# A change to a kernel

A Trainium2 kernel in Tile. Each change is traced through the code before it is run; then its result is given, and at the end why.

## The inputs

From the reference program:

~~~python
D_MODEL = 2048
BATCH = 1
SEQ = 256
DEPTH = 1
HEAD_DIM = 64
ATTN_WIDTH = D_MODEL // 2
N_Q_HEADS = ATTN_WIDTH // HEAD_DIM
N_KV_HEADS = N_Q_HEADS // 4
GQA_GROUP = N_Q_HEADS // N_KV_HEADS
N_BRANCH = 3
CMP_LEN = 32
CMP_STRIDE = 16
CMP_OVERLAP = CMP_LEN // CMP_STRIDE
SLC_LEN = 64
SLC_TOPK = 16
WINDOW = 512
Q_BLOCK = 64
CONV_CHANNELS = D_MODEL - ATTN_WIDTH
CONV_TAPS = 31
D_MIX = ATTN_WIDTH + CONV_CHANNELS
D_FF = ((8 * D_MODEL // 3 + 255) // 256) * 256
FFN_CONV_TAPS = 3
N_BUCKETS = 32
MAX_DISTANCE = 128
NORM_EPS = 1e-6
NEG_INF = -1e30
Q_COLS = ATTN_WIDTH
KV_COLS = N_BRANCH * 2 * N_KV_HEADS * HEAD_DIM
GATE_COLS = N_BRANCH * N_Q_HEADS
CONV_IN_COLS = 2 * CONV_CHANNELS
IN_COLS = Q_COLS + KV_COLS + GATE_COLS + CONV_IN_COLS
CHUNK = 64
Q_BLOCK_2 = 128
EPS = 1e-6
NEG_INF_2 = -1e30
MLA_HEADS = 16
MLA_Q_RANK = 768
MLA_KV_RANK = 512
MLA_NOPE = 128
MLA_ROPE = 64
MLA_V = 128
MLA_QK = MLA_NOPE + MLA_ROPE
ROPE_THETA = 10000.0
DIFF_HEADS = 8
def setup_inputs(seed=0):
    out = dict(first_inputs(seed))
    for name, value in second_inputs(seed + 1).items():
        if name != "x":
            out[name + "_2"] = value
    return out
def setup_inputs(seed=0):
    import zlib
    import numpy as np
    out = dict(_drawn_inputs(seed))
    spreads = {}
    factors = {'mix_norm_g': 3.949,
     'conv_b': 4.287,
     'conv_ln_g': 4.081,
     'conv_ln_b': 8.0,
     'ffn_norm_g': 3.248,
     'ffn_conv_b': 6.289,
     'attn_norm_g_2': 3.416,
     'b_gate_2': 21.687,
     'q_norm_g_2': 8.0,
     'kv_norm_g_2': 8.0,
     'lambda_k2_2': 4.734,
     'diff_norm_g_2': 24.047,
     'ffn_norm_g_2': 11.922,
     'final_norm_g_2': 21.855}
    for name, (base, spread) in spreads.items():
        noise = np.random.default_rng([zlib.crc32(name.encode()), seed]).standard_normal(out[name].shape)
        drawn = base * np.exp(spread * noise) if base else spread * noise
        out[name] = __import__('jax').numpy.asarray(drawn.astype(out[name].dtype))
    for name, factor in factors.items():
        out[name] = (out[name] * factor).astype(out[name].dtype)
    return out
~~~

## The kernel

This version passes the check below. Parts that the changes do not touch are left out, as marked.

~~~python
import math
from collections import deque
import numpy as np
import concourse.bass as bass
import concourse.tile as tile
from concourse import mybir
from concourse.masks import make_identity
F32 = mybir.dt.float32
F32R = mybir.dt.float32r
AF = mybir.ActivationFunctionType
ALU = mybir.AluOpType
AX = mybir.AxisListType
PSUM = bass.MemoryType.PSUM
DRAM = bass.MemoryType.DRAM
P = 128
T = 256
D = 2048
KT = D // P
DFF = 5632
FT = DFF // P
NG = 4
EPS = 1e-6
BIG = 3.0e38
NU = 65
AHEAD = 3
NRAW = 4
ORDER = ["c0", "c1", "c2", "g", "cmp", "slc", "c3", "q0", "win", "q1", "oa", "oc", "ob"]
RATES = {"c1": {"conv": 1}, "win": {"attn": 0.25}, "q1": {"attn": 1}}
def host_constants():
    f = np.float32
    j = np.arange(384)
    d = 255 - j
    n = np.maximum(d, 0)
    nf = np.maximum(n, 1).astype(f)
    large = 16 + (np.log(nf / f(16)) / f(math.log(8.0)) * f(16)).astype(np.int32)
    bucket = np.where(n < 16, n, np.minimum(large, 31))
    oh = np.zeros((32, 384), f)
    oh[bucket, j] = 1.0
    oh[:, d < 0] = 0.0
    mrow = np.zeros((16, 384), f)
    mrow[:, d < 0] = -1e30
    inv = f(10000.0) ** (-np.arange(0, 64, 2, dtype=f) / f(64))
    ang = np.arange(T).astype(f)[None, :] * inv[:, None]
    cos, sin = np.cos(ang).astype(f), np.sin(ang).astype(f)
    cs = np.zeros((T, 2, 2, 32), f)
    cs[:, 0] = cos.T[:, None, :]
    cs[:, 1, 0], cs[:, 1, 1] = -sin.T, sin.T
    p = np.arange(P)[:, None]
    s = np.arange(T)[None, :]
    bad = (s // 64) > ((p + P) // 64)
    mm = np.zeros((P, 2, T), f)
    mm[:, 0] = np.where(bad, f(-1e30), f(0))
    mm[:, 1] = np.where(bad, f(1e33), np.abs(p + P - s).astype(f))
    late = (np.arange(P) >= 31).astype(f).reshape(P, 1)
    return {"c_oh": oh, "c_mrow": mrow, "c_cs": cs.reshape(T, 128),
            "c_mm": mm.reshape(P, 2 * T), "c_late": late}
class Pipe:
    def __init__(self):
        self.q = deque()
        self.later = []
    def push(self, *stages, ready=None):
        self.q.append((stages, ready))
    def busy(self):
        return bool(self.q) or any(self.later)
    def step(self):
        now = self.later.pop(0) if self.later else []
        if self.q and (self.q[0][1] is None or self.q[0][1]()):
            unit = self.q.popleft()[0]
            if unit[0]:
# ... lines 70 to 77 left out
    def drain(self):
        while self.busy():
            self.step()
class Acts:
    def __init__(self, pipe):
        self.d = {}
        self.pipe = pipe if callable(pipe) else lambda kt: pipe
    def get(self, kt):
        while kt not in self.d:
            assert self.pipe(kt).busy()
            self.pipe(kt).step()
        return self.d[kt]
    def put(self, kt, hi, lo):
        self.d[kt] = (hi, lo)
def body(tc, A, out, stop=None, dbg=None):
    nc = tc.nc
    pools = []
    def pool(**kw):
        cm = tc.tile_pool(**kw)
        p_ = cm.__enter__()
        pools.append(cm)
        return p_
# ... lines 100 to 109 left out
    def nm(s):
        cnt[0] += 1
        return f"{s}{cnt[0]}"
    def U(s="u", dt=F32):
        return big.tile([P, 512], dt, name=nm(s), tag="U", bufs=NU)
    def two(t):
        return t.rearrange("p (a b) -> p a b", a=2)
    def small(s="s"):
        return sml.tile([P, 16], F32, name=nm(s), tag="sm")
    def bank(s="bg"):
        return psB.tile([P, 512], F32, name=nm(s), tag="bg")
    def mm(o, l, r, start=False, stop=False):
        pe.matmul(o, l, r, start=start, stop=stop, skip_group_check=True)
    items = []
    class Item:
        __slots__ = ("loads", "n", "mm", "post", "before", "raw", "hi", "lo", "pre")
    def add(loads, n, mmf, post=None, before=None, pre=None):
        it = Item()
        it.loads, it.n, it.mm, it.post, it.before, it.pre = loads, n, mmf, post, before, pre
        it.raw = None
        items.append(it)
    def wsrc(w, k0, nk, c0, n):
        return w[k0 * P:(k0 + nk) * P, c0:c0 + n].rearrange("(k p) c -> p k c", p=P)
    def chunk_loads(w, k0, nk, parts):
        n = sum(m for _, m in parts)
        res, o = [], 0
        for c0, m in parts:
            def dst(raw, o=o, m=m):
                return raw[:, :nk * n].rearrange("p (k c) -> p k c", k=nk)[:, :, o:o + m]
            res.append((dst, wsrc(w, k0, nk, c0, m)))
            o += m
        return res
    def xst(acc, x, hi, lo, n, first, last, toks=(0, 1)):
        xh, xl = x
        for t in toks:
            o = acc[t][:, :n]
            l1, l2 = xh[:, t * P:(t + 1) * P], xl[:, t * P:(t + 1) * P]
            mm(o, l1, hi, start=first)
            mm(o, l1, lo)
            mm(o, l2, hi, stop=last)
    def group(w, c0, n, kts, X, post, nk=2, before=None, mode=xst, parts=None, tail=None):
        st = {}
        nch = len(kts) // nk
        cut = nch - tail[0] if tail else nch
        def half_chunk(j, half, hi, lo, **kw):
            h3 = hi[:, :nk * n].rearrange("p (k c) -> p k c", k=nk)
            l3 = lo[:, :nk * n].rearrange("p (k c) -> p k c", k=nk)
            for kk in range(half * nk // 2, (half + 1) * nk // 2):
                mode(st["acc"], X.get(kts[j * nk + kk]), h3[:, kk], l3[:, kk], n,
                     j == 0 and kk == 0, j == nch - 1 and kk == nk - 1, **kw)
        def mk(j):
            def f(hi, lo, half):
                if j == 0 and half == 0:
                    st["acc"] = [psA.tile([P, 512], F32, name=nm("acc"), tag="acc")
                                 for _ in range(2)]
                if j < cut:
                    half_chunk(j, half, hi, lo)
                    return
                half_chunk(j, half, hi, lo, toks=(0,))
                st[j, half] = hi, lo
                if j == nch - 1 and half == 1:
                    tail[1](st["acc"])
                    for i in range(cut, nch):
                        for h in range(2):
                            half_chunk(i, h, *st[i, h], toks=(1,))
            return f
        for j in range(nch):
            ld = chunk_loads(w, kts[j * nk], nk, parts or [(c0, n)])
            add(ld, nk * n, mk(j), post=(lambda: post(st["acc"])) if j == nch - 1 else None,
                before=before if j == 0 else None)
    pipes = []
    def pump():
        for p_ in list(reversed(pipes)):
            rate = p_[1]() if callable(p_[1]) else p_[1]
            if not p_[0].busy():
                continue
            p_[2] += rate
            while p_[2] >= 0.999:
                p_[2] -= 1
                p_[0].step()
    state = {"loaded": 0, "split": 0}
    def load_upto(m):
        while state["loaded"] < min(m, len(items)):
            it = items[state["loaded"]]
            if it.pre:
                it.pre()
            if it.raw is None:
                it.raw = strm.tile([P, 1024], F32, name=nm("raw"), tag="raw", bufs=NRAW)
                for dst, src in it.loads:
                    nc.sync.dma_start(dst(it.raw), src)
            state["loaded"] += 1
    def load_early(its):
        for it in its:
            it.raw = U("raw")
            for dst, src in it.loads:
                act.dma_start(dst(it.raw), src)
    def split_upto(m):
        while state["split"] < min(m, len(items)):
            it = items[state["split"]]
            load_upto(state["split"] + 1)
            it.hi = strm.tile([P, 1024], F32R, name=nm("hi"), tag="hi", bufs=AHEAD + 1)
            it.lo = strm.tile([P, 1024], F32R, name=nm("lo"), tag="lo", bufs=AHEAD + 1)
# ... lines 212 to 218 left out
    def run_items(a, b):
        for i in range(a, b):
            it = items[i]
            split_upto(i + 1 + AHEAD)
            if it.before:
                it.before()
            for half in range(2):
                it.mm(it.hi, it.lo, half)
                pump()
            if it.post:
                it.post()
    ident = keep.tile([P, P], F32, name="ident")
    make_identity(nc, ident)
    avg = keep.tile([P, P], F32, name="avg")
    pool_e.memset(avg, 1.0 / 1024)
    late = keep.tile([P, 1], F32, name="late")
    gates = keep.tile([P, 2, 48], F32, name="gates")
    kc = keep.tile([P, 4, 16], F32, name="kc")
    nlam = keep.tile([P, 1], F32, name="nlam")
    dg8 = keep.tile([P, 2], F32, name="dg8")
    rstd = keep.tile([P, 2], F32, name="rstd")
    rsq = keep.tile([P, 2], F32, name="rsq")
    rs1 = keep.tile([P, 2], F32, name="rs1")
    xs = [keep.tile([P, D], F32, name=f"xs{t}") for t in range(2)]
    cols = keep.tile([P, 736], F32, name="cols")
# ... lines 244 to 253 left out
    ]
    offs, first_col = {}, []
    o_ = 0
    for blk in rows:
        first_col.append(o_)
        for name, r0, n in blk:
            offs.setdefault(name, o_)
            o_ += n
    def col(name, i):
        c = offs[name] + i
        return cols[:, c:c + 1]
    def load_rows(bi, eng):
        v = U("rows")
        o = 0
        for name, r0, n in rows[bi]:
            a = A[name]
            eng.dma_start(v[o:o + n, :P], bass.AP(tensor=a.tensor, offset=a.offset + r0 * P,
                                                  ap=[[P, n], [1, P]]))
            o += n
        return bi, v, o
    def turn_rows(bi, v, n):
        b = bank("rowsT")
        pe.transpose(b[:, :n], v[:n, :P], ident[:n, :n])
        act.copy(cols[:, first_col[bi]:first_col[bi] + n], b[:, :n])
    def bcast_row(eng, dst, a, o, n):
        eng.dma_start(dst, bass.AP(tensor=a.tensor, offset=a.offset + o, ap=[[0, P], [1, n]]))
    def w2d(name):
        a = A[name]
        return a[0] if len(a.shape) == 3 else a
    urgent = Pipe()
    pipes.append([urgent, 0.5, 0.0])
    def newton_rstd(r, v, n):
        s = small("sq")
        act.sqrt(s[:, :n], v)
        dve.reciprocal(r, s[:, :n])
        t = small("nt")
        dve.tensor_tensor(t[:, :n], r, r, op=ALU.mult)
        dve.tensor_tensor(t[:, :n], t[:, :n], v, op=ALU.mult)
        dve.tensor_scalar(t[:, :n], t[:, :n], -0.5, 1.5, op0=ALU.mult, op1=ALU.add)
        dve.tensor_tensor(r, r, t[:, :n], op=ALU.mult)
    def mean_sq(ss, ng, n):
        v = small("ms")
        dve.tensor_reduce(v[:, :2], ss[:, :2 * ng].rearrange("p (t g) -> p t g", t=2),
                          axis=AX.X, op=ALU.add)
        dve.tensor_scalar(v[:, :2], v[:, :2], 1.0 / n, EPS, op0=ALU.mult, op1=ALU.add)
        return v
    def turn4(src, c0, c1=None):
        b = bank("tr")
        for kk, c in enumerate((c0, c0 + P if c1 is None else c1)):
            for t in range(2):
                pe.transpose(b[:, kk * T + t * P: kk * T + (t + 1) * P], src[t][:, c:c + P],
                             ident)
        return b
    def turn_split(X, kt, src, c0, gain=None):
        b = turn4(src, c0)
        hi, lo = U("xh", F32R), U("xl", F32R)
        h, l = two(hi), two(lo)
        if gain is None:
            act.copy(hi, b)
            dve.tensor_tensor(lo, b, hi.bitcast(F32), op=ALU.subtract)
        else:
            for kk in range(2):
                act.activation(h[:, kk], two(b)[:, kk], AF.Copy, scale=gain(kt + kk))
            for kk in range(2):
                dve.scalar_tensor_tensor(l[:, kk], two(b)[:, kk], gain(kt + kk),
                                         h[:, kk].bitcast(F32), op0=ALU.mult, op1=ALU.subtract)
        for kk in range(2):
            X.put(kt + kk, h[:, kk], l[:, kk])
    def turn_plain(dst, src, c0, c1=None):
        act.copy(dst, turn4(src, c0, c1))
    def split_into(X, kt, f32tile):
        hi, lo = U("sh", F32R), U("sl", F32R)
        act.copy(hi, f32tile)
        dve.tensor_tensor(lo, f32tile, hi.bitcast(F32), op=ALU.subtract)
        for kk in range(2):
            X.put(kt + kk, two(hi)[:, kk], two(lo)[:, kk])
    def take(acc, scale, s="e", n=512):
        res = []
        for t in range(2):
            u = U(s)
            act.activation(u[:, :n], acc[t][:, :n], AF.Copy, scale=scale[:, t:t + 1])
            res.append(u)
        return res
    def square_sum(src, n, acc):
        j = U("junk")
        act.activation(j[:, :n], src, AF.Square, accum_out=acc)
    def xsl(t, n):
        return xs[t][:, n * 512:(n + 1) * 512]
    def residual(n, ss):
        def post(acc):
            for t in range(2):
                dve.tensor_tensor(xsl(t, n), acc[t], xsl(t, n), op=ALU.add)
            if ss is not None:
                for t in range(2):
                    square_sum(xsl(t, n), 512, ss[:, t * NG + n:t * NG + n + 1])
        return post
    def turn_group(X, n, gain):
        for j in range(2):
            urgent.push(lambda j=j: turn_split(X, 4 * n + 2 * j, xs, n * 512 + j * T, gain))
    def finish_norm(ss):
        v = mean_sq(ss, NG, D)
        newton_rstd(rstd, v[:, :2], 2)
    def boundary(n, ss, X, gain):
        r = residual(n, ss)
        def post(acc):
            r(acc)
            turn_group(X, n, gain)
            if n == NG - 1:
                finish_norm(ss)
        return post
    x_in = A["x"][0]
    xT = Acts(urgent)
    ss1 = small("ss1")
    allk = list(range(KT))
    def load_x(a, n):
        for t in range(2):
            nc.sync.dma_start(xs[t][:, a:a + n], x_in[t * P:(t + 1) * P, a:a + n])
    def start_piece(j):
        turn_split(xT, 2 * j, xs, j * T, lambda kt: col("mix_norm_g", kt))
    v0 = load_rows(0, act)
    load_x(0, T)
    turn_rows(*v0)
    vs = [load_rows(bi, pool_e) for bi in (1, 2, 3)]
    pool_e.dma_start(late, A["c_late"])
    start_piece(0)
    w_in = w2d("w_in")
    us, ys = {}, {}
    conv, attn = Pipe(), Pipe()
    mixT = Acts(lambda kt: conv if kt >= 8 else attn)
    def conv_in(q):
        def post(acc):
            s, u = U("sig"), U("ut")
            uu = [two(u)[:, 0], two(u)[:, 1]]
            for t in range(2):
                act.activation(two(s)[:, t], acc[t][:, :T], AF.Sigmoid, scale=rstd[:, t:t + 1])
                dve.scalar_tensor_tensor(uu[t], acc[t][:, T:], rstd[:, t:t + 1], two(s)[:, t],
                                         op0=ALU.mult, op1=ALU.mult)
            def f():
                us[q], ys[q] = U("u"), U("y")
                turn_plain(us[q], uu, 0)
                for k in range(30, -1, -1):
                    conv.push(lambda k=k: conv_tap(q, k))
                if q == 3:
                    conv_norm()
            urgent.push(None)
            urgent.push(f)
        return post
    def conv_group(q, before=None):
        group(w_in, None, 512, allk, xT, conv_in(q), before=before,
              parts=[(3632 + q * T, T), (2608 + q * T, T)])
    def conv_tap(q, k):
        u2, y2 = two(us[q]), two(ys[q])
        for kk in range(2):
            f = 2 * q + kk
            w = col("conv_w", k * 8 + f)
            if k == 30:
                act.activation(y2[:, kk], u2[:, kk], AF.Identity, scale=w, bias=col("conv_b", f))
            else:
                s = 30 - k
                dve.scalar_tensor_tensor(y2[:, kk, s:], u2[:, kk, :T - s], w, y2[:, kk, s:],
                                         op0=ALU.mult, op1=ALU.add)
    def conv_norm():
        st = {}
        def mean():
            b = st["m"] = bank("mean")
            for f in range(8):
                mm(b[:, :T], avg, two(ys[f // 2])[:, f % 2], start=f == 0, stop=f == 7)
        def center(q):
            mb = st["m"][:, :T].unsqueeze(1).broadcast_to([P, 2, T])
            dve.tensor_tensor(two(ys[q]), two(ys[q]), mb, op=ALU.subtract)
            s = st[q] = U("sqc")
            act.activation(s, ys[q], AF.Square)
        def var():
            b = st["v"] = bank("var")
            for f in range(8):
                mm(b[:, :T], avg, two(st[f // 2])[:, f % 2], start=f == 0, stop=f == 7)
        half_gb = keep.tile([P, 16], F32, name="half_gb")
        def rs():
            c = offs["conv_ln_g"]
            dve.tensor_scalar(half_gb, cols[:, c:c + 16], 0.5, None, op0=ALU.mult)
            b = st.pop("v")
            v, s = U("v"), U("sd")
            dve.tensor_scalar(v[:, :T], b[:, :T], EPS, None, op0=ALU.add)
            act.sqrt(s[:, :T], v[:, :T])
            st["vs"] = v, s
        def rs2():
            v, s = st["vs"]
            r, t = v[:, T:], s[:, T:]
            dve.reciprocal(r, s[:, :T])
            dve.tensor_tensor(t, r, r, op=ALU.mult)
            dve.tensor_tensor(t, t, v[:, :T], op=ALU.mult)
            dve.tensor_scalar(t, t, -0.5, 1.5, op0=ALU.mult, op1=ALU.add)
            dve.tensor_tensor(r, r, t, op=ALU.mult)
            st["r"] = r
        def scale(q):
            rb = st["r"].unsqueeze(1).broadcast_to([P, 2, T])
            y = ys[q]
            dve.tensor_tensor(two(y), two(y), rb, op=ALU.mult)
            h = U("th")
            for kk in range(2):
                f = 2 * q + kk
                act.activation(two(h)[:, kk], two(y)[:, kk], AF.Tanh,
                               scale=half_gb[:, f:f + 1], bias=half_gb[:, 8 + f:9 + f])
                act.activation(two(y)[:, kk], two(y)[:, kk], AF.Identity,
                               scale=half_gb[:, f:f + 1], bias=half_gb[:, 8 + f:9 + f])
            st[q] = h
        def silu(q):
            y = ys[q]
            dve.scalar_tensor_tensor(y, st[q], 1.0, y, op0=ALU.add, op1=ALU.mult)
            hi = st["hi", q] = U("sh", F32R)
            act.copy(hi, y)
        def low(q):
            hi, lo = st["hi", q], U("sl", F32R)
            dve.tensor_tensor(lo, ys[q], hi.bitcast(F32), op=ALU.subtract)
            for kk in range(2):
                mixT.put(8 + 2 * q + kk, two(hi)[:, kk], two(lo)[:, kk])
        for f in (mean, None):
            conv.push(f)
        for q in range(4):
            conv.push(lambda q=q: center(q))
        for f in (None, var, None, rs, None, None, rs2):
            conv.push(f)
        for q in range(4):
            conv.push(lambda q=q: scale(q), None, lambda q=q: silu(q), None, lambda q=q: low(q))
    kd, V = {}, {}
    qT = {}
    def gate_mode(acc, x, hi, lo, n, first, last):
        o = acc[0][0:n, :T]
        mm(o, hi, x[0], start=first)
        mm(o, hi, x[1])
        mm(o, lo, x[0], stop=last)
    def post_gates(acc):
        e = U("gt")
        act.copy(e[0:48, :T], acc[0][0:48, :T])
        urgent.push(lambda: turn_gates(e))
    def turn_gates(e):
        b = bank("gate")
        for t in range(2):
            pe.transpose(b[:, t * 48:(t + 1) * 48], e[0:48, t * P:(t + 1) * P], ident[0:48, 0:48])
            act.activation(gates[:, t], b[:, t * 48:(t + 1) * 48], AF.Sigmoid,
                           scale=rstd[:, t:t + 1])
        g0 = gates[:, 0].rearrange("p (h b) -> p h b", b=3)[:, :, 0]
        dve.tensor_scalar(g0, g0, late, None, op0=ALU.mult)
        dve.tensor_scalar(rsq, rstd, 0.125, None, op0=ALU.mult)
    w1t, w2t = {}, {}
    Vc = []
    def load_cmp():
        for i in range(2):
            w1t[i] = [U("w1a"), U("w1b")]
            src = A["cmp_w1"][0, i].rearrange("(l p) c -> p l c", p=P)
            for e in range(2):
                pool_e.dma_start(w1t[i][e].rearrange("p (l c) -> p l c", l=8),
                                 src[:, e * 8:(e + 1) * 8])
            w2t[i] = U("w2")
            pool_e.dma_start(w2t[i][0:64, :64], A["cmp_w2"][0, i])
    def post_cmp(acc):
        e = take(acc, rstd)
        st = {}
        def gather(i):
            def f():
                av = two(turn4(e, i * T))
                X_ = U("cx")
                X4 = X_.rearrange("p (h t) -> p h t", h=4)
                for l in range(2):
                    for hh in range(2):
                        dst = X4[l * 64:(l + 1) * 64, hh::2, :]
                        src = av[hh * 64:(hh + 1) * 64, :, l::2]
                        act.copy(dst, src)
                XA = U("cxa")
                c = offs["cmp_pos"] + i * 16
                for d, o in ((XA, 0), (X_, 8)):
                    dve.tensor_tensor(
                        d.rearrange("p (a b) -> p a b", b=8),
                        X_.rearrange("p (a b) -> p a b", b=8),
                        cols[:, c + o:c + o + 8].unsqueeze(1).broadcast_to([P, 64, 8]),
                        op=ALU.add)
                st[i] = (XA, X_)
            return f
        def hidden(i):
            def f():
                b = st[("b", i)] = bank("hid")
                o = b[0:64, :60]
                for lp in range(16):
                    e_, m = divmod(lp, 8)
                    xv = st[i][e_].rearrange("p (h n b) -> p h n b", h=4, b=8)
                    w = w1t[i][e_].rearrange("p (l c) -> p l c", l=8)[:, m]
                    mm(o, w, xv[:, :, e_:e_ + 15, m], start=lp == 0, stop=lp == 15)
            return f
        def silu():
            hk_ = st["hk"] = U("hidk")
            act.activation(hk_[0:64, :60], st.pop(("b", 0))[0:64, :60], AF.Silu)
            hv = st["hv"] = U("hidv")
            pool_e.memset(hv[0:64], 0.0)
            h4 = hv.rearrange("p (h g n) -> p h g n", h=4, g=4)
            src = st.pop(("b", 1))[0:64, :60].rearrange("p (h n) -> p h n", h=4)
            for g in range(4):
                act.activation(h4[0:64, :, g, 0:15], src, AF.Silu)
        def outk():
            b = bank("kc")
            for h0 in (0, 64):
                mm(b[h0:h0 + 64, :60], w2t[0][0:64, :64], st["hk"][0:64, :60], start=True,
                   stop=True)
            act.copy(kc[:, :, :15], b[:, :60].rearrange("p (h n) -> p h n", h=4))
        def outv():
# ... lines 558 to 562 left out
            for e_ in range(2):
# ... lines 564 to 570 left out
                Vc.append(v)
        for f in (gather(0), gather(1), hidden(0), hidden(1), silu, None, outk, outv):
            urgent.push(f)
    def post_kv(br):
        def post(acc):
            v = V[br] = U("v")
            k = U("kt")
            for t in range(2):
                act.activation(two(k)[:, t], acc[t][:, :T], AF.Copy, scale=rstd[:, t:t + 1])
                act.activation(two(v)[:, t], acc[t][:, T:], AF.Copy, scale=rstd[:, t:t + 1])
            def f():
                b = two(turn4([two(k)[:, 0], two(k)[:, 1]], 0))
                tiles = kd[br] = [U("kd0"), U("kd1")]
                for hh in range(2):
                    h0, h1 = hh * 64, 64 - hh * 64
                    k3 = two(tiles[hh])
                    act.copy(k3[h0:h0 + 64], b[h0:h0 + 64])
                    act.copy(k3[h1:h1 + 64], b[h0:h0 + 64])
            urgent.push(f)
        return post
    gsc = dram.tile([16, P, 384], F32, name="gsc")
    Mt, grp = {}, {}
    def bias_rows():
        t, r, m = U("oh"), U("rb"), U("mr")
        pool_e.dma_start(t[0:32, :384], A["c_oh"])
        pool_e.dma_start(r[0:32, :16], A["rel_bias"])
        pool_e.dma_start(m[0:16, :384], A["c_mrow"])
        def f():
            b = bank("g")
            mm(b[0:16, :384], r[0:32, :16], t[0:32, :384], start=True, stop=True)
            dve.tensor_tensor(m[0:16, :384], b[0:16, :384], m[0:16, :384], op=ALU.add)
            pool_e.dma_start(gsc, m[0:16, :384].unsqueeze(1).broadcast_to([16, P, 384]))
        for k in range(4):
            urgent.push(None)
        urgent.push(f)
    def load_M(hk):
        if hk > 3 or hk in Mt:
            return
        g_ = gsc[:, :, :]
        Mt[hk] = []
        for e in range(2):
            m = U("M")
            src = bass.AP(tensor=g_.tensor, offset=g_.offset + (4 * hk + 2 * e) * P * 384 + 127,
                          ap=[[383, P], [P * 384, 2], [1, T]])
            pool_e.dma_start(two(m), src)
            Mt[hk].append(m)
    def softmax_part(src, bias, dst, nmx, sums):
        dve.tensor_tensor_reduce(dst, src, bias, -1.0, BIG, op0=ALU.add, op1=ALU.min,
                                 accum_out=nmx)
        act.activation(dst, dst, AF.Exp, bias=nmx, scale=-1.0, accum_out=sums)
    def turn_probs(p_, s):
        b = bank("pt")
        pe.transpose(b[:, 0:P], p_[:, T:384], ident)
        pe.transpose(b[:, P:T], p_[:, 0:P], ident)
        pe.transpose(b[:, T:384], p_[:, P:T], ident)
        act.copy(s[:, :384], b[:, :384])
    def nsa_unit(hq, br):
# ... lines 628 to 630 left out
        st = {}
        def qk():
            if br == 0 and g == 0:
                load_M(hk)
                load_M(hk + 1)
# ... lines 636 to 638 left out
            K = two(kd[br][hk % 2])[:, hk // 2]
# ... lines 640 to 642 left out
            M = two(Mt[hk][g // 2])[:, g % 2]
# ... lines 644 to 647 left out
            if br == 0:
                K_ = kc[:, hk]
# ... lines 650 to 676 left out
        def tr():
            s = st["pt"] = U("pts")
            turn_probs(st.pop("p"), s)
        def av():
            G = grp[hk]
            first = G["o"] is None
            if first:
                G["o"] = psO.tile([P, 512], F32, name=nm("o"), tag="o")
            o = two(G["o"])[p0:p0 + 64, g // 2]
            s = st.pop("pt")
            v = two(V[br])
            cv = slice(hk * 64, (hk + 1) * 64)
            mm(o, v[:, 0, cv], s[:, 0:T], start=br == 0 and g < 2)
            mm(o[:, P:], v[:, 1, cv], s[:, T:384])
        if not (br == 1 and g == 3):
            return [qk, lambda: st["norm"](), tr, None, av]
        def pctr():
            b = bank("pct")
            pc = grp[hk]["pc"]
            for t in range(2):
                pe.transpose(b[:, t * P:(t + 1) * P], pc[:, t * P:(t + 1) * P], ident)
            s = st["pct"] = U("pcts")
            act.copy(s[:, :T], b[:, :T])
        def av_all():
            av()
            o = two(grp[hk]["o"])
            s = st.pop("pct")
            v = two(Vc[hk // 2])[:, hk % 2]
            for j in range(2):
                mm(o[:, j], v[:, j * P:(j + 1) * P], s[:, :T], stop=j == 1)
            split_into(mixT, 2 * hk, grp.pop(hk)["o"])
        return [qk, lambda: st["norm"](), tr, pctr, av_all]
    def post_q(j):
        def post(acc):
            e = take(acc, rsq)
            for b in range(2):
                def f(b=b):
                    hk = 2 * j + b
                    bk = turn4(e, b * T)
                    qT[hk] = [U("q"), U("q")]
                    for h in range(2):
                        pool_e.memset(qT[hk][h][64 - h * 64:128 - h * 64], 0.0)
                        act.copy(qT[hk][h][h * 64:h * 64 + 64], bk[h * 64:h * 64 + 64])
                    for br in range(2):
                        for hq in range(4 * hk, 4 * hk + 4):
                            attn.push(*nsa_unit(hq, br), ready=lambda br=br: br in kd)
                urgent.push(f)
        return post
    def start_norm(n):
        for t in range(2):
            square_sum(xsl(t, n), 512, ss1[:, t * NG + n:t * NG + n + 1])
        if n == 3:
            finish_norm(ss1)
    urgent.push(None)
    for n in range(4):
        urgent.push(lambda n=n: start_norm(n))
    rates = {}
    pipes.append([conv, lambda: rates.get("conv", 0), 0.0])
    pipes.append([attn, lambda: rates.get("attn", 0), 0.0])
    w_out = w2d("w_out")
    xT2 = Acts(urgent)
    ss2 = small("ss2")
    vf = []
    outs = {"oa": range(0, 4), "ob": range(4, 8), "oc": range(8, 16)}
    n_out = 0
    for name in ORDER:
        i0 = len(items)
        def bef(name=name):
            rates.update(RATES.get(name, {}))
            if name == "q0":
                load_M(0)
        if name[0] == "o":
            n_out += 1
            for n in range(NG):
                group(w_out, n * 512, 512, list(outs[name]), mixT,
                      residual(n, None) if n_out < 3 else
                      boundary(n, ss2, xT2, lambda kt: col("ffn_norm_g", kt)))
            if n_out < 3:
                items[i0 + 4].before = (
                    (lambda: vf.extend(load_rows(bi, pool_e) for bi in (4, 5, 6))) if n_out == 1
                    else (lambda: [turn_rows(*v) for v in vf]))
        elif name == "g":
            group(w_in, 2560, 48, allk, xT, post_gates, nk=8, mode=gate_mode)
            items[max(i0 - 12, 9)].before = lambda i0=i0: load_early(items[i0:i0 + 2])
        elif name == "cmp":
            group(w_in, 1024, 512, allk, xT, post_cmp)
            items[i0 - 5].before = load_cmp
        elif name == "slc":
            group(w_in, 1536, 512, allk, xT, post_kv(0))
        elif name == "win":
            group(w_in, 2048, 512, allk, xT, post_kv(1))
        elif name[0] == "c":
            conv_group(int(name[1]))
        else:
            group(w_in, 512 * int(name[1]), 512, allk, xT, post_q(int(name[1])))
        assert items[i0].before is None
        items[i0].before = bef
    items[1].pre = lambda: load_x(T, T)
    for n in (1, 2, 3):
        items[2 * n].pre = lambda n=n: load_x(n * 512, 512)
    for j in range(1, 8):
        assert items[j - 1].before is None or j == 1
        items[j - 1].before = lambda j=j: start_piece(j)
    assert items[7].before is None and items[11].before is None
    items[7].before = lambda: [turn_rows(*v) for v in vs]
    items[11].before = bias_rows
    hidT = Acts(urgent)
    sil = {}
    def taps3(src, y, f0):
        t2, y2 = two(src), two(y)
        for kk in range(2):
            f = f0 + kk
            c = lambda k: col("ffn_conv_w", k * 88 + f)
            act.activation(y2[:, kk], t2[:, kk], AF.Identity, scale=c(2),
                           bias=col("ffn_conv_b", f))
        for k, s in ((1, 1), (0, 2)):
            for kk in range(2):
                f = f0 + kk
                dve.scalar_tensor_tensor(y2[:, kk, s:], t2[:, kk, :T - s],
                                         col("ffn_conv_w", k * 88 + f), y2[:, kk, s:],
                                         op0=ALU.mult, op1=ALU.add)
    def ffn1_post(blk, gate):
        def post(acc):
            e = take(acc, rstd)
            for b in range(2):
                st = {}
                def f(b=b, st=st):
                    y = st["y"] = U("yf")
                    taps3(turn4(e, b * T), y, (44 if gate else 0) + 4 * blk + 2 * b)
                    if gate:
                        act.activation(y, y, AF.Silu)
                        sil[b] = y
                urgent.push(f)
                def g(b=b, st=st):
                    y = st["y"]
                    dve.tensor_tensor(y, y, sil.pop(b), op=ALU.mult)
                    split_into(hidT, 4 * blk + 2 * b, y)
                if not gate:
# ... lines 815 to 817 left out
    for blk in range(11):
        group(w_up, DFF + blk * 512, 512, allk, xT2, ffn1_post(blk, True))
        group(w_up, blk * 512, 512, allk, xT2, ffn1_post(blk, False))
    xT3 = Acts(urgent)
    ss3, ss4 = small("ss3"), small("ss4")
    w_down = w2d("w_down")
    gainb = {}
    def load_gain(name, n):
        g = gainb[n] = U("gb")
        bcast_row(nc.sync, g, A[name], n * 512, 512)
    def normed(n, ssa, ssb):
        def post(acc):
            g = gainb.pop(n)
            for t in range(2):
                dve.tensor_tensor(xsl(t, n), acc[t], xsl(t, n), op=ALU.add)
                square_sum(xsl(t, n), 512, ssa[:, t * NG + n:t * NG + n + 1])
            for t in range(2):
                dve.tensor_tensor(xsl(t, n), xsl(t, n), g, op=ALU.mult)
                if ssb is not None:
                    square_sum(xsl(t, n), 512, ssb[:, t * NG + n:t * NG + n + 1])
        return post
    def end_block1():
# ... lines 840 to 842 left out
        dve.tensor_reduce(w[:, :2], ss4[:, :8].rearrange("p (t g) -> p t g", t=2), axis=AX.X,
                          op=ALU.add)
        dve.tensor_tensor(w[:, :2], w[:, :2], rs1, op=ALU.mult)
        dve.tensor_tensor(w[:, :2], w[:, :2], rs1, op=ALU.mult)
        dve.tensor_scalar(w[:, :2], w[:, :2], 1.0 / D, EPS, op0=ALU.mult, op1=ALU.add)
        newton_rstd(rstd, w[:, :2], 2)
        dve.tensor_tensor(rstd, rstd, rs1, op=ALU.mult)
        dve.tensor_scalar(rsq, rstd, DS, None, op0=ALU.mult)
        def fix(t):
            dve.tensor_scalar(xs[t], xs[t], rs1[:, t:t + 1], None, op0=ALU.mult)
        urgent.push(lambda: fix(0))
        urgent.push(lambda: fix(1))
    def down1(n):
        nr = normed(n, ss3, ss4)
        def post(acc):
            nr(acc)
            turn_group(xT3, n, lambda kt: col("attn_norm_g_2", kt))
            if n == NG - 1:
                end_block1()
        return post
    for n in range(NG):
        group(w_down, n * 512, 512, list(range(FT)), hidT, down1(n),
              before=lambda n=n: load_gain("final_norm_g", n))
    MS = 1.0 / math.sqrt(192.0)
    DS = 1.0 / math.sqrt(128.0)
# ... lines 868 to 874 left out
    def load_b2():
# ... lines 876 to 887 left out
        dve.tensor_tensor(nlam, e[:, 3:4], e[:, 2:3], op=ALU.subtract)
        dve.tensor_scalar(nlam, nlam, -LAMBDA0, None, op0=ALU.add)
        c = offs["diff_norm_g_2"]
        dve.tensor_scalar(dg8, cols[:, c:c + 2], 1.0 - LAMBDA0, None, op0=ALU.mult)
    def rope(dst, src, nh):
# ... lines 893 to 897 left out
        for h in range(2):
            sn = cs[:, :, 1, h].unsqueeze(2).broadcast_to([P, 2, nh, 32])
            dve.tensor_tensor(t5[:, :, :, h], s5[:, :, :, 1 - h], sn, op=ALU.mult)
        for h in range(2):
            cn = cs[:, :, 0, h].unsqueeze(2).broadcast_to([P, 2, nh, 32])
            dve.tensor_tensor(d5[:, :, :, h], s5[:, :, :, h], cn, op=ALU.mult)
        for t in range(2):
            dve.tensor_tensor(dst[:, t], dst[:, t],
                              t5[:, t].rearrange("p n h c -> p n (h c)"), op=ALU.add)
    def post_c(i):
        def post(acc):
            n = 320 if i == 2 else 512
            for t, c in enumerate(take(acc, rstd, "c", n)):
                craw[t][i] = c
                if i == 0:
                    square_sum(c, 512, ssq[:, 2 * t:2 * t + 1])
                elif i == 1:
                    square_sum(c[:, :T], T, ssq[:, 2 * t + 1:2 * t + 2])
                    square_sum(c[:, T:], T, sskv[:, 2 * t:2 * t + 1])
                else:
                    square_sum(c[:, :T], T, sskv[:, 2 * t + 1:2 * t + 2])
            if i == 2:
                chain()
        return post
    def chain():
# ... lines 923 to 926 left out
        def sc():
            for t in range(2):
                q, kv = r[:, t:t + 1], r[:, 2 + t:3 + t]
                for i, a, b, s in ((0, 0, 512, q), (1, 0, T, q), (1, T, 512, kv), (2, 0, T, kv)):
                    c = craw[t][i][:, a:b]
                    dve.tensor_scalar(c, c, s, None, op0=ALU.mult)
        urgent.push(sc)
        for j in range(5):
            i, c0 = divmod(j * T, 512)
            X, kt, g = (cqT, 2 * j, "q_norm_g_2") if j < 3 else (ckvT, 2 * (j - 3), "kv_norm_g_2")
            urgent.push(lambda X=X, kt=kt, g=g, i=i, c0=c0: turn_split(
                X, kt, [craw[0][i], craw[1][i]], c0, lambda k: col(g, k)))
# ... lines 939 to 947 left out
            def g():
                b = bank("kr")
                for t in range(2):
                    pe.transpose(b[:, t * P:(t + 1) * P], dst[:, t * P:(t + 1) * P], ident)
                act.copy(kr[:, :T], b[:, :T])
                B2["kr"] = kr
            urgent.push(g)
        urgent.push(kpe)
    group(win2, 0, 512, allk, xT3, post_c(0), before=load_b2)
    group(win2, 512, 512, allk, xT3, post_c(1))
    group(win2, 1024, 320, allk, xT3, post_c(2))
    sg, bg = {}, {}
    def gate_group(br, n):
        def before():
            b = bg[(br, n)] = U("bgt")
            bcast_row(nc.sync, b, A["b_gate_2"], br * D + n * 512, 512)
        def post(acc):
            b = bg.pop((br, n))
            for t in range(2):
                s = U("sg")
                dve.scalar_tensor_tensor(s, acc[t], rstd[:, t:t + 1], b, op0=ALU.mult,
                                         op1=ALU.add)
                act.activation(s, s, AF.Sigmoid)
                sg[(br, n, t)] = s
        group(win2, 7488 + br * D + n * 512, 512, allk, xT3, post, before=before)
    gate_group(0, 0)
    pipes.append([mla, 0.5, 0.5])
    uq, ukv = w2d("w_uq_2"), w2d("w_ukv_2")
    hp = {}
    def post_uq(p):
        def post(acc):
# ... lines 979 to 982 left out
            for t in range(2):
                act.activation(e[t][:, :384], acc[t][:, :384], AF.Copy, scale=MS)
            def f():
                qn = h["qn"] = U("qn")
                turn_plain(qn, e, 0, 192)
                for t in range(2):
                    src = e[t][:, :384].rearrange("p (n c) -> p n c", n=2)[:, :, P:]
                    dve.tensor_copy(r[:, T + t * P:T + (t + 1) * P].rearrange(
                        "p (n c) -> p n c", n=2), src)
                rope(r4, r[:, T:].rearrange("p (t n c) -> p t n c", t=2, n=2), 2)
            def g():
                qr = h["qr"] = U("qr")
                b = bank("qr")
                for t in range(2):
                    pe.transpose(b[:, t * P:(t + 1) * P], r[:, t * P:(t + 1) * P], ident)
                act.copy(qr[:, :T], b[:, :T])
# ... lines 999 to 1010 left out
            def f():
                kn = h["kn"] = U("kn")
                turn_plain(kn, [two(k)[:, 0], two(k)[:, 1]], 0)
                yb = {}
                for hh in range(2):
                    mla.push(*mla_head(p, hh, yb))
            urgent.push(f)
        return post
    def mla_head(p, hh, yb):
        st = {}
# ... lines 1021 to 1041 left out
        def tr():
            s = st["pt"] = U("mpts")
            turn_probs(st.pop("p"), s)
        def av():
            s = st.pop("pt")
            v = two(hp[p]["v"])
            o = psO.tile([P, 512], F32, name=nm("mo"), tag="o")
# ... lines 1049 to 1058 left out
    for p in range(8):
        group(uq, p * 384, 384, list(range(6)), cqT, post_uq(p))
        group(ukv, p * 512, 512, list(range(4)), ckvT, post_ukv(p))
    for n in range(1, NG):
        gate_group(0, n)
    w_mla = w2d("w_mla_proj_2")
    mg = {}
    def post_mla(n):
        def post(acc):
            for t in range(2):
                m = mg[(n, t)] = sg.pop((0, n, t))
                dve.tensor_tensor(m, acc[t], m, op=ALU.mult)
        return post
    for n in range(NG):
        group(w_mla, n * 512, 512, allk, ymT, post_mla(n))
    pipes.append([dif, 0.5, 0.5])
    dp = {}
    def post_dq(p, key, sc):
        def post(acc):
            e = take(acc, sc)
            h = dp.setdefault(p, {})
            h[key] = [U(key), U(key)]
            for b in range(2):
                urgent.push(lambda b=b: turn_plain(h[key][b], e, b * T))
        return post
    def post_dv(p):
        def post(acc):
            h = dp[p]
            h["dv"] = take(acc, rstd, "dv")
            h["ss"] = small("dss")
            h["o"] = [None, None]
            for hh in range(2):
                dif.push(*diff_head(p, hh))
        return post
    def diff_head(p, hh):
        st = {}
        hd = 2 * p + hh
        def qk(m):
            def f():
                h = dp[p]
                if m == 0:
                    a = st["a"] = U("al")
                    act.activation(a[:, :T], two(B2["mm"])[:, 1], AF.Copy,
                                   scale=-(2.0 ** -(hd + 1)))
                    st["mx"], st["sm"] = small("mx"), small("sm")
                b = bank("ds")
                q, k = two(h["dq"][hh])[:, m], two(h["dk"][hh])[:, m]
                pt = st[m] = U("dp")
                mx, sm, al = st["mx"], st["sm"], st["a"]
                for t, o0, n in ((1, 0, T), (0, T, P)):
                    mm(b[:, o0:o0 + n], q[:, t * P:(t + 1) * P], k[:, :n], start=True, stop=True)
                for t, o0, n in ((1, 0, T), (0, T, P)):
                    c = 2 * m + t
                    softmax_part(b[:, o0:o0 + n], al[:, T - n:T], pt[:, o0:o0 + n],
                                 mx[:, c:c + 1], sm[:, c:c + 1])
                if m == 1:
                    r = small("r")
                    dve.reciprocal(r[:, :4], sm[:, :4])
                    dve.tensor_scalar(r[:, 2:4], r[:, 2:4], nlam, None, op0=ALU.mult)
                    p0, p1 = st[0], st.pop(1)
                    for t, o0, n in ((1, 0, T), (0, T, P)):
                        s = slice(o0, o0 + n)
                        dve.tensor_scalar(p0[:, s], p0[:, s], r[:, t:t + 1], None, op0=ALU.mult)
                        dve.scalar_tensor_tensor(p0[:, s], p1[:, s], r[:, 2 + t:3 + t], p0[:, s],
                                                 op0=ALU.mult, op1=ALU.add)
            return f
        def tr():
            s = st["pt"] = U("dpts")
            turn_probs(st.pop(0), s)
        def av():
            h = dp[p]
            s = st.pop("pt")
            v = h["dv"]
            o = psO.tile([P, 512], F32, name=nm("do"), tag="o")
# ... lines 1133 to 1140 left out
        def norm():
            h = dp[p]
            v = small("dvv")
            dve.tensor_scalar(v[:, :4], h["ss"][:, :4], 1.0 / T, EPS, op0=ALU.mult, op1=ALU.add)
            r = small("dr")
            newton_rstd(r[:, :4], v[:, :4], 4)
            for h_ in range(2):
                for t in range(2):
                    e = two(h["o"][h_])[:, t]
                    dve.tensor_scalar(e, e, r[:, 2 * h_ + t:2 * h_ + t + 1], None, op0=ALU.mult)
        def out_(h_):
            def f():
                e = two(dp[p]["o"][h_])
                turn_split(ydT, 4 * p + 2 * h_, [e[:, 0], e[:, 1]], 0,
                           lambda kt: dg8[:, kt % 2:kt % 2 + 1])
            return f
# ... lines 1157 to 1159 left out
    for p in range(4):
        group(win2, 1344 + p * 512, 512, allk, xT3, post_dq(p, "dq", rsq))
        group(win2, 3392 + p * 512, 512, allk, xT3, post_dq(p, "dk", rstd))
        group(win2, 5440 + p * 512, 512, allk, xT3, post_dv(p))
    for n in range(NG):
        gate_group(1, n)
    w_dif = w2d("w_diff_proj_2")
    def post_dif(n):
        def post(acc):
            ms = [mg.pop((n, t)) for t in range(2)]
            for t in range(2):
                s = sg.pop((1, n, t))
                dve.tensor_tensor(s, acc[t], s, op=ALU.mult)
                dve.tensor_tensor(ms[t], s, ms[t], op=ALU.add)
            for b in range(2):
                urgent.push(lambda b=b: turn_split(mgT, 4 * n + 2 * b, ms, b * T))
        return post
# ... lines 1177 to 1186 left out
    def ffn2_gate(acc):
        for t in range(2):
            s = sil[t] = U("t")
            act.activation(s, acc[t], AF.Silu, scale=rstd[:, t:t + 1])
    def ffn2_up(blk):
        def post(acc):
            hs = []
            for t in range(2):
                s = sil.pop(t)
                dve.scalar_tensor_tensor(s, acc[t], rstd[:, t:t + 1], s, op0=ALU.mult,
                                         op1=ALU.mult)
                hs.append(s)
            for b in range(2):
                urgent.push(lambda b=b: turn_split(hidT2, 4 * blk + 2 * b, hs, b * T))
        return post
# ... lines 1202 to 1207 left out
    def last_add(n, t, acc):
        x = xsl(t, n)
        dve.tensor_tensor(x, acc[t], x, op=ALU.add)
        square_sum(x, 512, ss6[t][:, n:n + 1])
    def down2(n):
        def post(acc):
            for t in range(2):
                last_add(n, t, acc)
            for t in range(2):
                x = xsl(t, n)
                dve.tensor_tensor(x, x, gainb[n], op=ALU.mult)
            if n == NG - 2:
                for t in range(2):
                    v = ss6[t]
                    dve.tensor_reduce(v[:, 8:9], v[:, :NG - 1], axis=AX.X, op=ALU.add)
                    dve.tensor_scalar(v[:, 8:9], v[:, 8:9], 1.0 / D, EPS, op0=ALU.mult,
                                      op1=ALU.add)
# ... lines 1225 to 1248 left out
    def warm_sqrt():
        load_gain("final_norm_g_2", NG - 1)
        w = small("wq")
        act.sqrt(w[:, :1], ss6[0][:, :1])
# ... lines 1253 to 1262 left out
_INS = ["x", "rel_bias", "mix_norm_g", "w_in", "cmp_pos", "cmp_w1", "cmp_w2", "conv_w", "conv_b",
# ... lines 1264 to 1268 left out
def kernel(**inputs):
# ... lines 1270 to 1275 left out
    for name, a in src.items():
        arrays[f"in_{name}"] = a
        args[name] = nc.dram_tensor(f"in_{name}", a.shape, mybir.dt.from_np(a.dtype),
                                    kind="ExternalInput").ap()
    out = nc.dram_tensor("out_0", (1, T, D), F32, kind="ExternalOutput").ap()
# ... lines 1281 to 1285 left out
~~~

## The check

Each version is built for the chip and then run in the instruction-level simulator with its race detector on. The run must end, and the outputs must be finite and agree with the reference within bounds. A version can fail by a data race, a semaphore race, a deadlock, NaN or inf, wrong values, a read of memory that it has not written, or a refusal by the build. The simulator fills memory that was never written with NaN and refuses most reads of bytes that still belong to an earlier tile. Tile gives a tile its slot at its first write; tiles of one tag take their slots in the order in which the code first writes them, while other ready work may be reordered; a deadlock over slots is found when the kernel is built.

## Change 1, to the kernel above

~~~diff
--- before.py
+++ after.py
@@ -24,6 +24,7 @@
 NU = 65
 AHEAD = 3
 NRAW = 4
+LN_DVE = 0
 ORDER = ["c0", "c1", "c2", "g", "cmp", "slc", "c3", "q0", "win", "q1", "oa", "oc", "ob"]
 RATES = {"c1": {"conv": 1}, "win": {"attn": 0.25}, "q1": {"attn": 1}}
 def host_constants():
@@ -281,6 +282,7 @@
         a = A[name]
         return a[0] if len(a.shape) == 3 else a
     urgent = Pipe()
+    rates = {}
     pipes.append([urgent, 0.5, 0.0])
     def newton_rstd(r, v, n):
         s = small("sq")
@@ -376,6 +378,7 @@
     vs = [load_rows(bi, pool_e) for bi in (1, 2, 3)]
     pool_e.dma_start(late, A["c_late"])
     start_piece(0)
+    start_piece(1)
     w_in = w2d("w_in")
     us, ys = {}, {}
     conv, attn = Pipe(), Pipe()
@@ -398,9 +401,8 @@
             urgent.push(None)
             urgent.push(f)
         return post
-    def conv_group(q, before=None):
-        group(w_in, None, 512, allk, xT, conv_in(q), before=before,
-              parts=[(3632 + q * T, T), (2608 + q * T, T)])
+    def conv_group(q):
+        group(w_in, None, 512, allk, xT, conv_in(q), parts=[(3632 + q * T, T), (2608 + q * T, T)])
     def conv_tap(q, k):
         u2, y2 = two(us[q]), two(ys[q])
         for kk in range(2):
@@ -445,21 +447,21 @@
             dve.tensor_scalar(t, t, -0.5, 1.5, op0=ALU.mult, op1=ALU.add)
             dve.tensor_tensor(r, r, t, op=ALU.mult)
             st["r"] = r
-        def scale(q):
-            rb = st["r"].unsqueeze(1).broadcast_to([P, 2, T])
-            y = ys[q]
-            dve.tensor_tensor(two(y), two(y), rb, op=ALU.mult)
-            h = U("th")
-            for kk in range(2):
-                f = 2 * q + kk
-                act.activation(two(h)[:, kk], two(y)[:, kk], AF.Tanh,
-                               scale=half_gb[:, f:f + 1], bias=half_gb[:, 8 + f:9 + f])
-                act.activation(two(y)[:, kk], two(y)[:, kk], AF.Identity,
-                               scale=half_gb[:, f:f + 1], bias=half_gb[:, 8 + f:9 + f])
-            st[q] = h
+        def scale(q, kk):
+            y = two(ys[q])[:, kk]
+            dve.tensor_tensor(y, y, st["r"], op=ALU.mult)
+            if kk == 0:
+                st[q] = U("th")
+            f = 2 * q + kk
+            g, b = half_gb[:, f:f + 1], half_gb[:, 8 + f:9 + f]
+            act.activation(two(st[q])[:, kk], y, AF.Tanh, scale=g, bias=b)
+            if LN_DVE:
+                dve.tensor_scalar(y, y, g, b, op0=ALU.mult, op1=ALU.add)
+            else:
+                act.activation(y, y, AF.Identity, scale=g, bias=b)
         def silu(q):
             y = ys[q]
-            dve.scalar_tensor_tensor(y, st[q], 1.0, y, op0=ALU.add, op1=ALU.mult)
+            dve.scalar_tensor_tensor(y, st.pop(q), 1.0, y, op0=ALU.add, op1=ALU.mult)
             hi = st["hi", q] = U("sh", F32R)
             act.copy(hi, y)
         def low(q):
@@ -474,7 +476,8 @@
         for f in (None, var, None, rs, None, None, rs2):
             conv.push(f)
         for q in range(4):
-            conv.push(lambda q=q: scale(q), None, lambda q=q: silu(q), None, lambda q=q: low(q))
+            conv.push(lambda q=q: scale(q, 0))
+            conv.push(lambda q=q: scale(q, 1), None, lambda q=q: silu(q), None, lambda q=q: low(q))
     kd, V = {}, {}
     qT = {}
     def gate_mode(acc, x, hi, lo, n, first, last):
@@ -730,7 +733,13 @@
     urgent.push(None)
     for n in range(4):
         urgent.push(lambda n=n: start_norm(n))
-    rates = {}
+    def hook(i, f):
+        g = items[i].before
+        def both():
+            if g:
+                g()
+            f()
+        items[i].before = both
     pipes.append([conv, lambda: rates.get("conv", 0), 0.0])
     pipes.append([attn, lambda: rates.get("attn", 0), 0.0])
     w_out = w2d("w_out")
@@ -752,15 +761,15 @@
                       residual(n, None) if n_out < 3 else
                       boundary(n, ss2, xT2, lambda kt: col("ffn_norm_g", kt)))
             if n_out < 3:
-                items[i0 + 4].before = (
+                hook(i0 + 4, (
                     (lambda: vf.extend(load_rows(bi, pool_e) for bi in (4, 5, 6))) if n_out == 1
-                    else (lambda: [turn_rows(*v) for v in vf]))
+                    else (lambda: [turn_rows(*v) for v in vf])))
         elif name == "g":
             group(w_in, 2560, 48, allk, xT, post_gates, nk=8, mode=gate_mode)
-            items[max(i0 - 12, 9)].before = lambda i0=i0: load_early(items[i0:i0 + 2])
+            hook(max(i0 - 12, 9), lambda i0=i0: load_early(items[i0:i0 + 2]))
         elif name == "cmp":
             group(w_in, 1024, 512, allk, xT, post_cmp)
-            items[i0 - 5].before = load_cmp
+            hook(max(i0 - 5, 8), load_cmp)
         elif name == "slc":
             group(w_in, 1536, 512, allk, xT, post_kv(0))
         elif name == "win":
@@ -769,17 +778,14 @@
             conv_group(int(name[1]))
         else:
             group(w_in, 512 * int(name[1]), 512, allk, xT, post_q(int(name[1])))
-        assert items[i0].before is None
-        items[i0].before = bef
+        hook(i0, bef)
     items[1].pre = lambda: load_x(T, T)
     for n in (1, 2, 3):
         items[2 * n].pre = lambda n=n: load_x(n * 512, 512)
     for j in range(1, 8):
-        assert items[j - 1].before is None or j == 1
-        items[j - 1].before = lambda j=j: start_piece(j)
-    assert items[7].before is None and items[11].before is None
-    items[7].before = lambda: [turn_rows(*v) for v in vs]
-    items[11].before = bias_rows
+        hook(j - 1, lambda j=j: start_piece(j))
+    hook(7, lambda: [turn_rows(*v) for v in vs])
+    hook(11, bias_rows)
     hidT = Acts(urgent)
     sil = {}
     def taps3(src, y, f0):
~~~

### Trace

1. The hunks in order.
- `LN_DVE = 0`: a Python constant.
- `rates = {}`: the same dict, moved up beside `urgent`.
- `start_piece(1)` added after `start_piece(0)`: reads `xs[0]` and `xs[1]`, and takes one `bg` bank and two `U` tiles.
- `conv_group`: loses its `before` argument.
- `scale(q, kk)`: the work on `ys[q]` and the `th` tile is cut in halves of 256 columns.
- `silu`: `st.pop(q)` instead of `st[q]`.
- The push loop: one more unit per `q` on `conv`.
- `hook(i, f)`: chains a function behind `items[i].before`; it replaces the direct assignments at `i0+4`, `max(i0-12, 9)`, `i0-5` (now `max(i0-5, 8)`), `i0`, items 0 to 6, 7 and 11.

2. `rates` is read only through lambdas and `bef`, all called later. The move changes no value: `pump` reads `rates.get("conv", 0)` after `bef` has run. `conv_group(int(name[1]))` passes one argument, so the dropped parameter is unused.

3. The halves of `scale`. For q=0: unit `scale(0, 0)` multiplies columns 0:256 by `st["r"]`, a [128, 256] slice, so both operands have the same shape. It makes `st[0] = U("th")`, replacing the `sqc` tile, whose last reader `var` was pushed before `rs` and `rs2`. Tanh writes `th` half 0, then Identity rewrites y in place. Unit `scale(0, 1)` uses f=1 and half 1 of the same `th`. The last trip has q=3, f=6 and 7, with bias columns 14 and 15 of the 16-column `half_gb`. Both halves are written before `silu(0)`, which sits two stages behind `scale(0, 1)` and pops `st[0]`; `low` uses `st["hi", q]` and `ys[q]`, not `st[q]`. Parts of `Pipe.step` are left out, but units are popped in order and the stages of one unit follow their first. Closed: `if kk == 0: st[q] = U("th")` precedes every use.

4. `LN_DVE` is 0, so the `dve.tensor_scalar` branch with two pointer scalars is never emitted. The Identity keeps its [P, 1] scale and bias, which the Trainium skill allows as per-partition pointer operands of an ACTIVATE.

5. The hook indices. `c0`, `c1`, `c2` have 8 items each (16 k-tiles, nk=2), so `g` starts at 24 with two items (nk=8) and `cmp` at 26. `load_early` goes to max(12, 9)=12, `load_cmp` to max(21, 8)=21, `bias_rows` to 11, and the `turn_rows` list to 7. None of these displaces another function: `hook` saves `g` before it rebinds. On item 0 `bef` for `c0` now runs in front of `start_piece(1)`. `RATES.get("c0", {})` is empty and the name is not `q0`, so it does nothing. Closed.

6. The output hooks. For `oa` (4 k-tiles, 2 items per group), `i0+4` is the first item of the third group; for `oc` (8 k-tiles, 4 items per group) it is the first item of the second. Their `before` is None, so `hook` gives the same call as before.

7. The added `start_piece(1)`. It runs `turn_split(xT, 2, xs, 256, ...)`. `turn4(src, 256)` then loops c over 256 and 384 and t over 0 and 1: `pe.transpose(b[...], src[t][:, c:c + P], ident)`. It therefore reads `xs[0][:, 256:512]` and `xs[1][:, 256:512]`. Who has written those bytes by then?

8. Writers of `xs` up to this place: `load_x(0, T)` writes `xs[t][:, a:a + n]` with a=0, n=256, that is columns 0 to 255 and nothing else. Columns 256 to 511 come from `items[1].pre = lambda: load_x(T, T)`. That lambda is attached much further down, and `it.pre()` is called in `load_upto`, reached from `split_upto` once the items are run. When `start_piece(1)` is traced, `items` is still empty: no `group` call has been made. The residual writes of `xs` come later still. So the read is traced before any write of these bytes.

9. Could the scheduler put the load in front? The dependencies are taken from the order in which the code accesses the tile. The transpose is the earlier access, and the later DMA must wait for it as a write after a read. Reordering of ready work cannot exchange the two. The slot exists, because `load_x(0, T)` was a first write of each `xs` tile, so the missing bytes are not a slot matter: they are the tile's own columns, never filled.

10. The gains are not at fault: `col("mix_norm_g", kt)` for kt 2 and 3 comes from `turn_rows(*v0)`, already traced for piece 0. The new call keeps the piece 0 form: same operand shapes, `bg` bank columns 0:512, `xh` and `xl` of 512 columns. Only the source is wrong.

11. Does the duplicate in the loop repair it? `hook(0, start_piece(1))` still runs for j=1, in `run_items` behind `split_upto(4)`, which has called `items[1].pre`. That second call reads loaded columns and its `X.put` overwrites `d[2]` and `d[3]`. Item 0 uses k-tiles 0 and 1 only, and item 1, the first user of 2 and 3, gets the second pair. So the final product does not take the first pair. This removes the route to a wrong output, but not the read: four transposes, two `act.activation` Copies and two `dve.scalar_tensor_tensor` instructions are still traced on NaN-filled bytes.

12. How that shows. The memory of `xs` columns 256:512 is filled with NaN in the simulator; the transposes carry it into the bank. The primary event is the read of unwritten memory; NaN along the way is its consequence. No race is involved, since the later DMA is ordered behind the read.

13. Space and slots: the extra pair `xh`, `xl` is never read by a matmul, so it is released soon after its own accesses and puts no lasting load on the 65 `U` slots.

14. Weighing: the split `scale` and the hooks close by steps 3 to 6. The fault met first, on every schedule, is the added `start_piece(1)` reading `xs[t][:, 256:512]` with only `load_x(0, T)` in front. The forecast is a read of memory never written; NaN on the way is the nearest alternative, and a pass is left only if dead NaN results go unnoticed.

Verdict before the run: it reads memory that it has not written, or goes out of bounds (chance of passing: 7 in 100).

### Result

The version produced NaN or inf.

~~~text
NonfiniteError: tr10_133 has 32768 nan elements, 100%
~~~

## Trying a fix

Steps 7 and 8 found it. tr10_133 is the bank of the added start_piece(1); its 32768 NaN elements are one 128 by 256 half. Loading columns 256:512 in front keeps the early piece; the late load and the repeated piece of step 11 then go.

~~~diff
--- before.py
+++ after.py
@@ -379,4 +379,5 @@
     pool_e.dma_start(late, A["c_late"])
     start_piece(0)
+    load_x(T, T)
     start_piece(1)
     w_in = w2d("w_in")
@@ -780,8 +781,7 @@
             group(w_in, 512 * int(name[1]), 512, allk, xT, post_q(int(name[1])))
         hook(i0, bef)
-    items[1].pre = lambda: load_x(T, T)
     for n in (1, 2, 3):
         items[2 * n].pre = lambda n=n: load_x(n * 512, 512)
-    for j in range(1, 8):
+    for j in range(2, 8):
         hook(j - 1, lambda j=j: start_piece(j))
     hook(7, lambda: [turn_rows(*v) for v in vs])
~~~

Both transposed halves now follow their load, and k-tiles 2 and 3 are put once, before item 1 asks for them. Pieces 2 to 7 keep their items and their loads. One xh and xl pair lives slightly longer from the start, far below 65 U slots. The split scale adds four conv units, which shifts later first writes a little; that unseen slot or timing effect is the remaining risk. Chance of passing: 91 in 100.

The patched version passed the check.

The pass confirms that loading columns 256 to 511 ahead of the early piece removes the NaN; the patched version was not run on a chip. The patch cures the fault and keeps the early piece 1. It gives up the place of that load behind item 0's weights on `nc.sync`, and drops the repeat of piece 1. The split `scale` passed with the rest. The printed code shows no other place to mend.

## Why change 1 failed

The deciding rule is the simulator's: memory never written holds NaN. The traced order of accesses in the code fixes which write a read can see. Before the change piece 1 ran only in item 0's `before`, after `split_upto(4)` had called `items[1].pre`.

On a chip (not run) the early pair would hold leftover bytes, but the second `X.put` replaces entries 2 and 3 before item 1 takes them, so by the printed code the output would not be harmed.

The trace in hindsight. The cause was reached, but the kind of failure forecast was a read of unwritten memory, while the result reports NaN. Steps 7 and 8 decided it.

Step 12's "The primary event is the read of unwritten memory" holds as the mechanism but is false as to how the fault shows. Step 14's "The forecast is a read of memory never written" falls with it.

Step 3 rested partly on the left-out lines of `step`; the patched version keeps the split `scale` and passed. The first result settles that the NaN values read from the bank tr10_133 are noticed, even where the final product does not take the result. No second fault showed.

To carry over. When a call that consumes a loaded tile is moved ahead of the item loop, check which column range each load has already been issued for at that point, since later loads may hang on an item's `pre`. A second, correct call that makes the early result dead does not keep this simulator from reporting its NaN.
